# A change to a kernel

A Trainium2 kernel in raw Bass. Each change is traced through the code before it is run; then its result is given, and at the end why.

## The inputs

From the reference program:

~~~python
D_MODEL = 1024
BATCH = 1
SEQ = 256
DEPTH = 1
DEC_BATCH = 8
DEC_SEQ = 1
PAST_LEN = 2048
PAGE_SIZE = 128
N_MEM = 256
CHUNK = 128
A_GROUPS = 4
A_GROUP_DIM = 128
A_WIDTH = A_GROUPS * A_GROUP_DIM
B_PAIRS = ((128, 1), (512, 4), (2048, 16))
B_HEADS_PER_GROUP = 4
B_HEADS = B_HEADS_PER_GROUP * len(B_PAIRS)
B_HEAD_DIM = 64
B_WIDTH = B_HEADS * B_HEAD_DIM
B_OUT = B_HEADS_PER_GROUP * B_HEAD_DIM
BAND_BLOCK = 128
C_HEADS = 4
C_HEAD_DIM = 128
C_WIDTH = C_HEADS * C_HEAD_DIM
N_BRANCH = 3
REL_BUCKETS = 32
REL_MAX_DIST = 2048
N_EXPERTS = 32
TOP_K = 4
D_FF = D_MODEL
SWIGLU_LIMIT = 7.0
SWIGLU_ALPHA = 1.702
MOE_BLOCK = 128
EPS = 1e-6
NEG_INF = -1e30
IN_SPLITS = (B_WIDTH, 2 * B_WIDTH, 3 * B_WIDTH, 3 * B_WIDTH + A_WIDTH, 3 * B_WIDTH + 2 * A_WIDTH, 3 * B_WIDTH + 2 * A_WIDTH + C_WIDTH)
IN_WIDTH = 3 * B_WIDTH + 2 * A_WIDTH + C_WIDTH + N_BRANCH * D_MODEL
kernel_name = 'hybrid_gmlp_dilated_moe_step'
~~~

The reference program's inputs, by name, type and shape:

~~~text
x_prompt: float32 [1, 256, 1024]
x_sample: float32 [8, 1, 1024]
cache_win0_kv: float32 [1, 8, 128, 2, 4, 64]
cache_win1_kv: float32 [1, 8, 512, 2, 4, 64]
cache_win2_kv: float32 [1, 8, 2048, 2, 4, 64]
cache_mem_kv: float32 [1, 8, 256, 2, 4, 128]
mem_prompt: float32 [1, 256, 1024]
rel_bias: float32 [32, 12]
norm_mix: float32 [1, 1024]
norm_mem: float32 [1, 1024]
w_in: float32 [1, 1024, 6912]
ln_v_g: float32 [1, 512]
ln_v_b: float32 [1, 512]
w_spatial: float32 [1, 4, 128, 128]
b_spatial: float32 [1, 4, 128]
w_mem_kv: float32 [1, 1024, 1024]
w_branch_a: float32 [1, 512, 1024]
w_branch_b: float32 [1, 256, 1024]
w_branch_c: float32 [1, 512, 1024]
w_out: float32 [1, 1024, 1024]
norm_ffn: float32 [1, 1024]
w_router: float32 [1, 1024, 32]
b_router: float32 [1, 32]
w_gate_up: float32 [1, 32, 1024, 2048]
b_gate_up: float32 [1, 32, 2048]
w_down: float32 [1, 32, 1024, 1024]
b_down: float32 [1, 32, 1024]
norm_final: float32 [1024]
~~~

## The kernel

This version passes the check below. Parts that the changes do not touch are left out, as marked.

~~~python
import math
from contextlib import ExitStack
import concourse.bass as bass
import numpy as np
from concourse import mybir
F32 = mybir.dt.float32
BF16 = mybir.dt.bfloat16
I32 = mybir.dt.int32
U32 = mybir.dt.uint32
ALU = mybir.AluOpType
ACT = mybir.ActivationFunctionType
AX = mybir.AxisListType
P = 128
D = 1024
KD = D // P
SEQ = 256
NS = 8
NT = SEQ + NS
TILES = ((0, 128), (128, 128), (256, NS))
PAIRS = ((128, 1), (512, 4), (2048, 16))
NG = len(PAIRS)
HPG = 4
# ... lines 23 to 31 left out
E = 32
# ... lines 33 to 39 left out
SLOTS = 64
# ... lines 41 to 45 left out
HALF = NS // 2
# ... lines 47 to 49 left out
PAIRED = KD // 2
PARTS = 3
# ... lines 52 to 95 left out
def schedule():
# ... lines 97 to 110 left out
    for n in range(len(units) + 2):
# ... lines 112 to 115 left out
        if 1 <= n <= len(units):
            s += [("turn", n - 1, units[n - 1])]
# ... lines 118 to 124 left out
            s += [("svb", VALUE_ROUNDS[n]), ("svc", VALUE_ROUNDS[n])]
        if n in ROUND_TURNS:
            s += [("svbt", ROUND_TURNS[n]), ("svct", ROUND_TURNS[n])]
    for br in "cb":
        for m in range(KD):
            s += [("p", br, m), ("g", br, m)]
            if br == "b" and m < 4:
# ... lines 132 to 138 stand in the diff
LAST_USE = {("kc", 3): 0, ("vc", 1): 1, ("q", 3): 2, ("k", 1): 3, ("k", 5): 4, ("v", 1, 0): 5, ("v", 1, 1): 6, ("qc", 3): 7,
            ("zv", 1): 8, ("zu", 3): 9}
for _n, _br in enumerate("acb"):
    LAST_USE[("g", _br, 3)] = 10 + 3 * _n
    LAST_USE[("p", _br, 7)] = 11 + 3 * _n
    LAST_USE[("g", _br, 7)] = 12 + 3 * _n
# ... lines 145 to 151 stand in the diff
    steps = schedule()
    job = {s: n for n, s in enumerate([s for s in steps if s[0] in ROTATING])}
    last_job = {n: job[s] + 1 for s, n in LAST_USE.items()}
    caches = [I[f"cache_win{g}_kv"] for g in range(NG)]
    with ExitStack() as ctx:
        def sb(name, shape, dt=F32):
            return ctx.enter_context(nc.sbuf_tensor(name, shape, dt))
        def sem(name):
            return ctx.enter_context(nc.semaphore(name))
# ... lines 161 to 181 left out
        q_parts = scratch[0:PARTS * E, 3584:4224].bitcast(BF16)
# ... lines 183 to 186 left out
        merged = sb("merged", [P, KD, NT])
        memT = merged[:, :, 0:NM]
        x1 = sb("x1", [P, 3, D])
# ... lines 190 to 193 left out
        kvt = sb("kvt", [P, 2 * 3 * BW])
# ... lines 195 to 208 left out
        ident, triu, before, flip, valid = (sq[:, 0:P], sq[:, P:2 * P], sq[:, 2 * P:3 * P], sq[:, 3 * P:4 * P],
                                            sq[:, 4 * P:4 * P + 3])
# ... lines 211 to 217 left out
        g_mix, g_mem, g_ffn = vec[:, 0:KD], vec[:, KD:2 * KD], vec[:, 2 * KD:3 * KD]
# ... lines 219 to 246 left out
        wr = sb("wr", [P, KD, E])
        br = sb("br", [P, E])
        flat_qk = qk[:, :, :].rearrange("p a b -> p (a b)")
        xr = flat_qk[:, 0:3 * D].rearrange("p (t c) -> p t c", t=3)
# ... lines 251 to 255 left out
        xparts = kvt[:].bitcast(BF16).rearrange("p (a t c) -> p a t c", a=PARTS, t=3)
# ... lines 257 to 262 left out
        sel_p = bT_all[:, 648:744].bitcast(BF16).rearrange("p (t s) -> p t s", t=3)
# ... lines 264 to 270 left out
        lg = small[:, 0:96].rearrange("p (t e) -> p t e", t=3)
        mx8 = small[:, 96:120].rearrange("p (t e) -> p t e", t=3)
# ... lines 273 to 277 left out
        ex = small[:, 880:976].rearrange("p (t e) -> p t e", t=3)
# ... lines 279 to 288 left out
        psum = ctx.enter_context(nc.psum_tensor("psum", [P, 8 * 512], F32))
        bank = [psum[:, n * 512:(n + 1) * 512] for n in range(4)]
        wide = [psum[:, (4 + 2 * n) * 512:(6 + 2 * n) * 512] for n in range(2)]
        p_h, p_hT, p_y, p_x = psum[:, 0:1024], psum[:, 1024:2048].rearrange("p (k s) -> p k s", k=KD), wide[0][:, 0:512], wide[0][:, 512:1024]
# ... lines 293 to 298 left out
        s_sq, s_vecr, s_wsp, s_rel, s_sels, s_lnw, s_bsp, s_w00 = (sem("in_" + n) for n in (
            "square", "vectors", "wsp", "rel", "sample", "lnw", "bsp", "w00"))
        s_router_in, s_gfin_in, s_brow_in, s_grow_in = sem("in_router"), sem("in_gfin"), sem("in_brow"), sem("in_g_ffn_row")
        s_mem_in = [sem(f"in_mem{t}") for t in range(2)]
        s_x_in, s_xagain = sem("in_x"), sem("in_x_again")
        s_block_in = [sem(f"block_in{n}") for n in range(4)]
        s_chunk_in = [sem(f"chunk_in{n}") for n in range(CHUNKS)]
        s_used = sem("chunks_used")
        s_job = sem("job_done")
        s_taken = [sem(f"taken{n}") for n in range(3)]
        s_done = {n: sem("ready_" + n) for n in (
            "ones", "vec", "wspT", "rel_aug", "hrow", "sbias", "xn", "memn", "memT", "xT", "kcT", "kvc", "q", "k", "v", "ktok", "qc",
            "qs", "vts", "sdiag", "selfb", "sk", "va", "vraw", "uT", "aT", "sexp", "sprob", "parmax", "bs", "cs", "th", "merged",
            "masks", "posm", "bexp", "lgs")}
        s_hstore, s_hank, s_kv_in, s_kv_used, s_out = sem("hankel_stored"), sem("in_hankel"), sem("kv_in"), sem("kv_used"), sem("out")
        s_kvin = [sem(f"kv_in{n}") for n in range(KEYS)]
        s_qzero, s_qhi, s_qrest, s_qmid, s_qlow, s_qspread, s_qspreadc, s_qread = (
            sem("sample_q_" + n) for n in ("zeroed", "high", "rest", "mid", "low", "spread", "spread_c", "read"))
        s_valin = [sem(f"values_in{n}") for n in range(HALF)]
        s_kvout, s_kvcout, s_vaout = sem("out_kv"), sem("out_memkv"), sem("out_chunk_v")
        s_copy = sem("out_shift")
        s_score, s_max, s_exp, s_prob, s_turned, s_pt, s_mixed, s_mixout = (sem("att_" + n) for n in (
            "scores", "max", "exp", "probs", "turned", "probs_t", "mixed", "out"))
        s_ss, s_ms, s_rt, s_rs = sem("sum_squares"), sem("mean_square"), sem("root"), sem("inv_root")
        s_tmax, s_texp = sem("top_shifted"), sem("top_exp")
        s_accout, s_ylast = sem("experts_summed"), sem("last_y_tok")
        s_dve, s_act = sem("dve_step"), sem("act_step")
        s_p, s_pg, s_selb, s_gath, s_xf, s_gu, s_h, s_hturn, s_silu, s_actv, s_ytok, s_gturn, s_gT, s_scat, s_acc, s_y = (
            sem("moe_" + n) for n in ("select", "gated_select", "bias_select", "gathered", "x_rows", "gate_up", "h", "h_turned", "silu",
                                      "act", "y_tok", "g_turned", "gT", "scattered", "added", "y"))
# ... lines 329 to 335 stand in the diff
            eng.wait_ge(s_taken[job[s] % 3], job[s] // 3 + 1)
        block = ctx.enter_context(nc.Block())
        @block.sync
        def _(sp):
            with nc.allow_non_contiguous_dma(reason="small vectors"):
                for t in range(2):
                    sp.dma_start(mem_tok[:, t, :], I["mem_prompt"][0, t * P:(t + 1) * P, :]).then_inc(s_mem_in[t], 16)
                sp.dma_start(x1[:, 0:2, :], I["x_prompt"][0].rearrange("(t p) c -> p t c", p=P)).then_inc(s_x_in, 16)
                sp.dma_start(x1[0:NS, 2, :], I["x_sample"][:, 0, :]).then_inc(s_x_in, 16)
            copies = []
            for b in range(NS):
                copies.append((2, slice(b, b + 1)))
                if b == 3:
                    copies.append((1, slice(0, 4)))
            copies += [(1, slice(4, 8)), (0, slice(0, 8))]
# ... lines 351 to 359 left out
            for n, (name, src) in enumerate(blocks):
# ... lines 361 to 365 left out
                if name == "gc1":
                    sp.wait_ge(s_mixed, 2 * (CH + HPG))
                    sp.dma_start(x1[:, 0:2, :], I["x_prompt"][0].rearrange("(t p) c -> p t c", p=P)).then_inc(s_xagain, 16)
                    sp.dma_start(x1[0:NS, 2, :], I["x_sample"][:, 0, :]).then_inc(s_xagain, 16)
                    sp.wait_ge(s_kvcout, 16)
                    sp.dma_start(brow, I["b_gate_up"][0]).then_inc(s_brow_in, 16)
                    sp.dma_start(g_row, I["norm_ffn"].to_broadcast([P, D])).then_inc(s_grow_in, 16)
# ... lines 373 to 408 left out
            sp.wait_ge(s_done["posm"], 1)
# ... lines 410 to 415 left out
            sp.dma_start(O[0][0, 0:P], x1[:, 0, :]).then_inc(s_out, 16)
            sp.wait_ge(s_fin, 2)
            sp.dma_start(O[0][0, P:2 * P], x1[:, 1, :]).then_inc(s_out, 16)
            sp.wait_ge(s_fin, 3)
            sp.dma_start(O[1][:, 0, :], x1[0:NS, 2, :]).then_inc(s_out, 16)
# ... lines 421 to 423 left out
        def _(pool):
# ... lines 425 to 427 left out
            with nc.allow_non_contiguous_dma(reason="small vectors"):
# ... lines 429 to 432 left out
                pool.dma_start(lnw[:, 0, :], I["ln_v_g"].to_broadcast([P, 512])).then_inc(s_lnw, 16)
                pool.dma_start(lnw[:, 1, :], I["ln_v_b"].to_broadcast([P, 512])).then_inc(s_lnw, 16)
                pool.dma_start(bsp.rearrange("p g i -> p (g i)"),
                              I["b_spatial"].rearrange("d g i -> d (g i)").to_broadcast([P, AG * P])).then_inc(s_bsp, 16)
                pool.dma_start(w00[:], I["w_spatial"][:, :, 0, 0].to_broadcast([P, AG])).then_inc(s_w00, 16)
                pool.dma_start(wr[:], I["w_router"][0].rearrange("(k p) e -> p k e", p=P)).then_inc(s_router_in, 16)
                pool.dma_start(br[:], I["b_router"].to_broadcast([P, E])).then_inc(s_router_in, 16)
# ... lines 440 to 446 left out
            def stream(a, b, rows_b, rows_c, landed):
# ... lines 448 to 451 left out
                for n, rows in enumerate(rows_c):
                    pool.dma_start(rows, src if len(rows_c) == 1 else src[:, n:n + 1, :]).then_inc(landed, 16)
# ... lines 454 to 457 left out
            def values(b):
                if b < 2:
                    pool.wait_ge(s_kv_used, NS - 1 + b)
                elif b == 2:
                    pool.wait_ge(s_vaout, 16)
                    pool.wait_ge(s_job, job[("sp", AG - 1)] + 1)
                    pool.wait_ge(s_done["lgs"], 1)
# ... lines 465 to 477 left out
            for a, rows in ((0, k_tok), (1, v_tok)):
                for g, (w, _) in enumerate(PAIRS):
                    c = slice(g * 256, (g + 1) * 256)
                    first = 0 if w >= SEQ else 1
                    dst = O[2 + g][0, 0, :, a].rearrange("(t p) h c -> p t (h c)", p=P)
                    pool.dma_start(dst, rows[:, first:2, c]).then_inc(s_kvout, 16)
                    pool.dma_start(O[6 + g][0, :, w - 1, a].rearrange("b h c -> b (h c)"), rows[0:NS, 2, c]).then_inc(s_kvout, 16)
# ... lines 485 to 488 left out
            pool.wait_ge(s_done["va"], 1)
            pool.dma_start(O[9][0, :, 0].rearrange("b g c -> b (g c)"), va[0:NS, 2, :]).then_inc(s_vaout, 16)
            pool.wait_ge(s_done["lgs"], 1)
            nc.gpsimd.partition_all_reduce(smax[:], samp[:], P, bass.bass_isa.ReduceOp.max).then_inc(s_done["parmax"], 1)
            for b in range(2, NS):
                values(b)
            pool.wait_ge(s_job, job[("rt",)] + 1)
            nc.gpsimd.memset(y_tok, 0.0).then_inc(s_yzero, 1)
            nc.gpsimd.memset(acc[:], 0.0).then_inc(s_acczero, 1)
# ... lines 498 to 504 left out
        def _(pe):
            def mm(out, lhsT, rhs, start=True, stop=True, **kw):
                return nc.tensor.matmul(out, lhsT, rhs, start=start, stop=stop, **kw)
            def turn(out, in_, n):
                return nc.tensor.transpose(out, in_, ident[0:n, 0:n])
# ... lines 510 to 526 left out
            pe.wait_ge(s_done["ones"], 2)
            for s in steps:
# ... lines 529 to 551 left out
                elif kind == "memT":
                    k, = a
                    pe.wait_ge(s_done["memn"], 1)
                    for t in range(2):
                        last = turn(o[:, t * P:(t + 1) * P], mem_tok[:, t, k * P:(k + 1) * P], P)
                elif kind == "xT":
                    k, = a
                    pe.wait_ge(s_done["xn"], 1)
# ... lines 560 to 603 left out
                elif kind == "selfb":
                    pe.wait_ge(s_done["sdiag"], 1)
                    last = mm(o[:, 0:NS * NH], ones[0:NS, :], sdiag[:].rearrange("p b h -> p (b h)"))
                elif kind == "skb":
# ... lines 608 to 615 left out
                    mm(spread_b[b % 2][:, 512:BW], spread, q_parts[:, 512:BW]).then_inc(s_qspread, 1)
                elif kind == "skc":
# ... lines 618 to 620 left out
                    mm(spread_c, pick_b[:, b:b + 1].to_broadcast([PARTS * E, P]), q_parts[:, BW:BW + 512]).then_inc(s_qspreadc, 1)
# ... lines 622 to 644 left out
                elif kind == "vat":
                    pe.wait_ge(s_done["va"], 1)
# ... lines 647 to 652 left out
                elif kind == "p":
                    br_, m = a
                    if br_ == "a":
                        pe.wait_ge(s_done["aT"], 1 + AG)
# ... lines 657 to 667 left out
                elif kind == "score":
# ... lines 669 to 671 left out
                    if what == "C":
                        mm(wide[0][:, 0:NM], qcT[:, h, t * P:(t + 1) * P], kcT[:, h, :]).then_inc(s_score, 1)
# ... lines 674 to 712 left out
                elif kind == "ssum":
                    pe.wait_ge(s_done["sexp"], 2)
                    last = mm(o[:, 0:NS * (NH + 2 * CH)], ones[:], samp[:])
                elif kind == "svb":
                    r, = a
                    if r == 0:
                        pe.wait_ge(s_done["sprob"], 1)
# ... lines 720 to 722 left out
                    for g in range(NG):
                        for i in range(HALF):
                            last = mm(o[32 * i:32 * i + HPG, 0:HPG * HD], pb[:, r * HALF + i, g, :], v_b[i][:, g, :], g == 0, g == NG - 1)
                elif kind == "svc":
                    r, = a
                    pc = sC.rearrange("p (b t h) -> p b t h", b=NS, t=2)
                    for t in range(2):
                        for i in range(HALF):
                            rows = v_c[i][0][:, t, :] if len(v_c[i]) == 1 else v_c[i][t][:, 0, :]
                            last = mm(o[32 * i:32 * i + CH, 0:CH * CD], pc[:, r * HALF + i, t, :], rows, t == 0, t == 1)
                elif kind in ("svbt", "svct"):
                    r, = a
                    taken(pe, kind[:3], r)
                    c0, cn = (0, 2) if kind == "svbt" else (HPG * HD, CH)
                    rows = 32 * (HALF - 1) + HPG
                    for i in range(cn):
                        last = turn(o[:, i * P:i * P + rows], mixed_s[:, c0 + i * P:c0 + (i + 1) * P], rows)
                elif kind == "wo":
                    t, n = a
                    pe.wait_ge(s_done["merged"], 3 * KD)
# ... lines 743 to 751 stand in the diff
                    n, = a
                    taken(pe, "wos", n)
                    last = mm(o[0:NS, :], sample_sum, sample_part[:, n, :])
# ... lines 755 to 769 stand in the diff
                    taken(pe, "rt")
                    for t, (t0, tn) in enumerate(TILES):
                        last = mm(o[0:tn, t * E:(t + 1) * E], lgT[:, t0:t0 + tn], quarters)
                elif kind == "pos":
                    pe.wait_ge(s_done["masks"], 1)
                    for t in range(3):
                        for u in range(t + 1):
                            mm(o[:, t * E:(t + 1) * E], before_b[:] if u == t else ones_b[:], mskb[:, u, :], u == 0, u == t)
                    for t in range(3):
# ... lines 779 to 794 stand in the diff
                    pe.wait_ge(s_acc, n32 * KD + 2 * (j - 1))
                cs = slice(j * P, (j + 1) * P)
                mm(p_a[j % 2][0], y_upper[:, cs], gT[0:SLOTS, :])
                mm(p_a[j % 2][1], y_lower[:, cs], gT[SLOTS:2 * SLOTS, :]).then_inc(s_scat, 1)
            def turn_gates():
                for t, (t0, tn) in enumerate(TILES):
                    last = turn(p_gT[:, t0:t0 + tn], sel_g[0:tn, t, :], tn)
                last.then_inc(s_gturn, 1)
            def column_pair(out, stationary, left, right, first, final):
                mm(out[0:SLOTS], stationary, left, first, final, skip_group_check=True)
                return mm(out[SLOTS:2 * SLOTS], stationary, right, first, final, skip_group_check=True)
# ... lines 806 to 812 stand in the diff
                    for n in range(len(job) - 3, len(job)):
                        pe.wait_ge(s_taken[n % 3], n // 3 + 1)
                with pe.Fori(0, E) as i:
                    n33 = b * (E + 1) + i
                    n32 = b * E + i
                    for k in range(KD):
                        if k == 0:
# ... lines 820 to 835 left out
                        if k == PAIRED + 1:
                            pe.wait_ge(s_selb, n32 + 1)
                            for n in range(2):
                                column_pair(p_h[:, n * 512:(n + 1) * 512], sel_b[0:PARTS * E, 0:SLOTS], bias[0:PARTS * E, n * 512:(n + 1) * 512],
                                            bias[0:PARTS * E, D + n * 512:D + (n + 1) * 512], False, False)
# ... lines 841 to 844 left out
                    for half in range(2):
                        pe.wait_ge(s_h, n32 * 2 + (half + 1))
                        for k in range(half * PAIRED, (half + 1) * PAIRED):
                            first = k // 4 * 4 * P + k % 4
                            last = turn(p_hT[:, k, :], h_tok[:, first:first + 4 * P - 3:4], P)
                        last.then_inc(s_hturn, 1)
                    gather(n33 + 2)
# ... lines 852 to 865 left out
            with pe.If(flag > SLOTS):
# ... lines 867 to 869 left out
            def turn_sums(t):
                t0, tn = TILES[t]
                for k in range(KD):
                    mm(joined[t][0:tn, k * P:(k + 1) * P], acc[:, k, t0:t0 + tn], ident, k % 4 == 0, False, skip_group_check=True)
            def last_expert(t):
                t0, tn = TILES[t]
                mm(joined[t][0:tn, 0:512], gT[0:SLOTS, t0:t0 + tn], y_upper, False, True, skip_group_check=True)
                mm(joined[t][0:tn, 512:1024], gT[SLOTS:2 * SLOTS, t0:t0 + tn], y_lower, False, True,
# ... lines 878 to 886 stand in the diff
        @block.vector
        def _(dve):
            done = [0]
            def seq(ins):
                done[0] += 1
                ins.then_inc(s_dve, 1)
                dve.wait_ge(s_dve, done[0])
            def rms_scale(r, n, count):
# ... lines 895 to 900 stand in the diff
            rms_scale(stat[:, 0:2], D, 2)
            dve.wait_ge(s_rt, 1)
            seq(V.reciprocal(stat[:, 0:2], stat[:, 0:2]))
            for t in range(2):
                ins = V.tensor_scalar(mem_tok[:, t, :], mem_tok[:, t, :], stat[:, t:t + 1], None, ALU.mult)
                if t == 0:
                    seq(ins)
            ins.then_inc(s_done["memn"], 1)
            for s in steps:
# ... lines 910 to 922 left out
                elif kind == "wsp":
                    ready()
                    V.tensor_tensor(wspT, o.rearrange("p (g i) -> p g i", g=AG),
                                        triu.unsqueeze(1).to_broadcast([P, AG, P]), ALU.mult).then_inc(free, 1)
                    V.tensor_copy(pick_b[:], quarters[0:PARTS * E, 0:NS])
# ... lines 928 to 931 left out
                elif kind == "memT":
                    k, = a
                    ready()
                    V.tensor_scalar(memT[:, k, :], o[:, 0:NM], g_mem[:, k:k + 1], None, ALU.mult).then_inc(free, 1)
                elif kind == "xn":
# ... lines 937 to 943 left out
                    ins.then_inc(s_done["xn"], 1)
                elif kind == "xT":
                    k, = a
                    ready()
                    V.tensor_scalar(hT[:, k, :], o[:, 0:NT], g_mix[:, k:k + 1], None, ALU.mult).then_inc(free, 1)
                elif kind == "q":
                    ready()
                    V.tensor_scalar(qT[:, a[0], :], o[:, 0:NT], B_SCALE, None, ALU.mult).then_inc(free, 1)
# ... lines 952 to 959 left out
                elif kind in ("qs", "qcs"):
# ... lines 961 to 964 left out
                    if kind == "qcs":
# ... lines 966 to 969 left out
                        V.tensor_tensor(sdiag[:], ident[0:NS, 0:NS].unsqueeze(2).to_broadcast([NS, NS, NH]),
                                        slog[:].unsqueeze(1).to_broadcast([NS, NS, NH]), ALU.mult).then_inc(s_done["sdiag"], 1)
                elif kind == "qrest":
                    dve.wait_ge(s_qhi, 1)
                    V.tensor_tensor(qs, qs, q_parts[0:NS, :], ALU.subtract).then_inc(s_qrest, 1)
                elif kind == "qlow":
                    dve.wait_ge(s_qmid, 1)
                    V.tensor_tensor(q_parts[2 * E:2 * E + NS, :], qs, q_mid, ALU.subtract).then_inc(s_qlow, 1)
# ... lines 978 to 985 left out
                elif kind == "sdot":
# ... lines 987 to 989 left out
                    V.tensor_tensor(prod[:, 0:BW], kv_b[b % KEYS].rearrange("p g c -> p (g c)"), spread_b[b % 2], ALU.mult).then_inc(s_qread, 1)
# ... lines 991 to 993 left out
                    V.tensor_tensor(prod.rearrange("p (t c) -> p t c", t=2), kv_c[b % KEYS], spread_c.unsqueeze(1).to_broadcast([P, 2, 512]),
                                    ALU.mult).then_inc(s_qread, 1)
# ... lines 996 to 998 left out
                elif kind == "norm_v":
# ... lines 1000 to 1015 left out
                    dve.sem_inc(s_done["va"], 1)
                elif kind == "vat":
# ... lines 1018 to 1022 left out
                    V.tensor_tensor(t3, o[:, 0:AG * NS].rearrange("p (g b) -> p g b", g=AG),
                                        w00[:].unsqueeze(2).to_broadcast([P, AG, NS]), ALU.mult).then_inc(free, 1)
                    own()
                    seq(V.tensor_tensor(t3, t3, bsp[:, :, 0:1].to_broadcast([P, AG, NS]), ALU.add))
                    V.tensor_tensor(uT[:, :, SEQ:NT], uT[:, :, SEQ:NT], t3, ALU.mult).then_inc(s_done["aT"], 1)
                elif kind == "sp":
# ... lines 1029 to 1031 left out
                    V.tensor_tensor(t2, o[:, 0:SEQ].rearrange("p (t i) -> p t i", t=2),
                                        bsp[:, g, :].unsqueeze(1).to_broadcast([P, 2, P]), ALU.add).then_inc(free, 1)
                    own()
                    seq(V.tensor_tensor(uT[:, g, 0:SEQ], uT[:, g, 0:SEQ], tmp[1][:, 0:SEQ], ALU.mult))
                    dve.sem_inc(s_done["aT"], 1)
                elif kind == "slog":
# ... lines 1038 to 1040 left out
                    dve.sem_inc(s_done["lgs"], 1)
                elif kind == "stop":
                    dve.wait_ge(s_done["parmax"], 1)
# ... lines 1044 to 1057 left out
                    dve.sem_inc(s_done["lgs"], 1)
                elif kind == "ssum":
# ... lines 1060 to 1074 left out
                    dve.sem_inc(s_done["sprob"], 1)
# ... lines 1076 to 1095 left out
                elif kind == "score":
# ... lines 1097 to 1099 left out
                    if what == "C":
                        seq(V.tensor_reduce(m, wide[0][:, 0:NM], AX.X, ALU.max))
                        V.tensor_scalar(m, m, -C_SCALE, None, ALU.mult).then_inc(s_max, 1)
                    else:
# ... lines 1104 to 1106 left out
                        V.tensor_scalar(m, m, -1.0, None, ALU.mult).then_inc(s_max, 1)
# ... lines 1108 to 1114 left out
                    V.tensor_scalar(pv, pv, r, None, ALU.mult).then_inc(s_prob, 1)
# ... lines 1116 to 1124 left out
                elif kind == "g":
# ... lines 1126 to 1130 left out
                    V.scalar_tensor_tensor(tmp[i % 2], th[i % 2][:], 1.0, o[:, 0:NT], ALU.add, ALU.mult).then_inc(s_taken[n % 3], 1)
                    dve.wait_ge(s_taken[n % 3], n // 3 + 1)
                    if br_ == "a":
                        if m == 0:
                            taken(dve, "kct", 1)
                        V.tensor_scalar(merged[:, m, :], tmp[i % 2], 0.5, None, ALU.mult).then_inc(s_done["merged"], 1)
                    else:
                        seq(V.scalar_tensor_tensor(merged[:, m, :], tmp[i % 2], 0.5, merged[:, m, :], ALU.mult, ALU.add))
                        dve.sem_inc(s_done["merged"], 1)
                elif kind in ("wo", "woz"):
                    t, n2 = a if kind == "wo" else (2, a[0])
                    tn = TILES[t][1]
                    cs = slice(n2 * 512, (n2 + 1) * 512)
# ... lines 1144 to 1146 left out
                    V.tensor_tensor(x1[0:tn, t, cs], x1[0:tn, t, cs], o[0:tn, :], ALU.add).then_inc(free, 1)
                    own()
                    V.tensor_tensor(xr[0:tn, t, cs], x1[0:tn, t, cs], g_row[0:tn, cs], ALU.mult).then_inc(s_xq, 1)
                elif kind == "xt":
                    t, n2 = a
                    t0, tn = TILES[t]
                    if n2 == 0:
                        ready()
                        ks = slice(0, KD if t == 2 else 4)
                        V.tensor_copy(rowsT[:, ks, t0:t0 + tn], o[:, 0:ks.stop * tn].rearrange("p (k t) -> p k t", t=tn)).then_inc(free, 1)
                elif kind == "scale":
                    g, = a
                    cs = slice(24, 26) if g == 0 else slice(26, 27)
                    dve.wait_ge(s_ss, (9, 11)[g])
                    seq(V.tensor_tensor(stat[:, cs], stat[:, cs.start + 8:cs.stop + 8], stat[:, cs.start + 11:cs.stop + 11], ALU.add))
                    V.tensor_scalar(stat[:, cs], stat[:, cs], 1.0 / D, EPS, ALU.mult, ALU.add).then_inc(s_ms, 1)
                    dve.wait_ge(s_rt, 4 + g)
                    V.reciprocal(stat[:, cs], stat[:, cs]).then_inc(s_scale, 1)
                elif kind == "rest":
                    t, = a
                    tn = TILES[t][1]
                    dve.wait_ge(s_xhi, NORMED[t] + 1)
                    dve.wait_ge(s_job, job[("xt", t, 0 if t == 2 else 1)] + 1)
# ... lines 1170 to 1180 stand in the diff
                        dve.wait_ge(s_kvout, 16 * 12)
                        V.memset(xparts[0:PARTS * E, 0, 2, :], 0.0)
                        V.memset(small[:, 0:880], 0.0)
                        V.memset(lowest[0:SLOTS, :], -3.4028234663852886e38)
# ... lines 1185 to 1190 stand in the diff
                    elif part == 3:
                        dve.wait_ge(s_bmid, 2)
                        V.tensor_tensor(bias[2 * E:3 * E, 0:2 * D], brow, flat_qk.bitcast(BF16)[0:E, 0:2 * D], ALU.subtract).then_inc(s_bias, 1)
                elif kind == "lg":
                    ready()
                    dve.wait_ge(s_router_in, 32)
                    dve.wait_ge(s_scale, 2)
                    for t, (_, tn) in enumerate(TILES):
                        ins = V.scalar_tensor_tensor(lg[0:tn, t, :], o[0:tn, t * E:(t + 1) * E], stat[0:tn, 24 + NORMED[t]:25 + NORMED[t]],
                                                     br[0:tn, :], ALU.mult, ALU.add)
                        if t < 2:
                            seq(ins)
                    ins.then_inc(free, 1)
                    own()
                elif kind == "top":
# ... lines 1206 to 1212 stand in the diff
                                        idf[:, :, 0:TOPK].unsqueeze(2).to_broadcast([P, 3, E, TOPK]), ALU.is_equal))
# ... lines 1214 to 1219 stand in the diff
                    for n in range(1, PARTS):
                        seq(V.tensor_copy(posm[n * E:n * E + NS, 2, :], posm[0:NS, 2, :]))
            def count_over():
                n = job[("pos",)]
                seq(V.tensor_reduce(most, bank[n % 3][0:1, 3 * E:4 * E], AX.X, ALU.max))
                V.tensor_copy(over[:], most).then_inc(s_taken[n % 3], 1)
                dve.wait_ge(s_taken[n % 3], n // 3 + 1)
                dve.sem_inc(s_done["posm"], 1)
            def gate_weights():
                dve.wait_ge(s_texp, 1)
                seq(V.tensor_tensor(gw, ex, msk, ALU.mult))
                seq(V.tensor_reduce(gsum, gw, AX.X, ALU.add))
                seq(V.reciprocal(gsum, gsum))
                seq(V.tensor_tensor(gw, gw, gsum.unsqueeze(2).to_broadcast([P, 3, E]), ALU.mult))
                seq(V.tensor_scalar(gws[:], gw, 1.0 / ALPHA, None, ALU.mult))
# ... lines 1235 to 1237 left out
                V.tensor_copy(gate_slots[:, :, :, 0, :], gw.unsqueeze(2).to_broadcast([P, 3, 2, E])).then_inc(s_pg, 1)
            def select_p(b, e):
                first = iota[:, b * SLOTS:(b + 1) * SLOTS] if isinstance(b, int) else iota[:, bass.ds(b * SLOTS, SLOTS)]
                place = posm[:, :, e:e + 1] if isinstance(e, int) else posm[:, :, bass.ds(e, 1)]
                V.tensor_tensor(sel_p, first.unsqueeze(1).to_broadcast([P, 3, SLOTS]), place.to_broadcast([P, 3, SLOTS]),
                                ALU.is_equal).then_inc(s_p, 1)
            def add_up(n32, j):
                dve.wait_ge(s_scat, n32 * PAIRED + (j + 1))
                for c, part in ((j, 0), (PAIRED + j, 1)):
                    V.tensor_tensor(acc[:, c, :], p_a[j % 2][part], acc[:, c, :], ALU.add).then_inc(s_acc, 1)
            def one_pass(b):
                if not isinstance(b, int):
# ... lines 1250 to 1255 stand in the diff
                with dve.Fori(0, E) as i:
                    n33 = b * (E + 1) + i
                    n32 = b * E + i
                    dve.wait_ge(s_p, n33 + 1)
                    dve.wait_ge(s_gturn, n32 + 1)
                    V.tensor_tensor(sel_g.rearrange("p t (a s) -> p t a s", a=2), sel_p.unsqueeze(2).to_broadcast([P, 3, 2, SLOTS]),
                                    gws[:, :, bass.ds(i, 1)].unsqueeze(3).to_broadcast([P, 3, 2, SLOTS]), ALU.mult).then_inc(s_pg, 1)
                    V.tensor_copy(sel_b[0:PARTS * E, 0:SLOTS],
                                  expert_row[:, bass.ds(i, 1)].to_broadcast([PARTS * E, SLOTS])).then_inc(s_selb, 1)
# ... lines 1265 to 1269 left out
                    for half in range(2):
                        hs = slice(half * 512, (half + 1) * 512)
                        dve.wait_ge(s_gu, n32 * 2 + (half + 1))
                        V.tensor_scalar(h_tok[:, hs], p_h[:, hs], LIMIT, lowest[:, 0:1], ALU.min, ALU.max).then_inc(s_h, 1)
                    for half in range(2):
                        ks = slice(half * PAIRED, (half + 1) * PAIRED)
                        dve.wait_ge(s_silu, n32 * 2 + (half + 1))
                        V.scalar_tensor_tensor(actT[:, ks, :], p_hT[:, ks, SLOTS:2 * SLOTS], 1.0, silu[:, ks, :], ALU.add,
                                               ALU.mult).then_inc(s_actv, 1)
# ... lines 1279 to 1281 left out
            with dve.If(flag > SLOTS):
# ... lines 1283 to 1292 left out
            def finish(t):
# ... lines 1294 to 1296 left out
                V.scalar_tensor_tensor(x1[0:tn, t, :], x1[0:tn, t, :], stat[0:tn, 28 + t:29 + t], gfin[0:tn, :], ALU.mult,
                                       ALU.mult).then_inc(s_fin, 1)
# ... lines 1299 to 1309 left out
        def _(act):
# ... lines 1311 to 1334 left out
            for s in steps:
# ... lines 1336 to 1393 left out
                elif kind == "stop":
                    act.wait_ge(s_done["lgs"], 2)
                    A.activation(samp[:], samp[:], ACT.Exp).then_inc(s_done["sexp"], 1)
                    A.activation(sself[:], sself[:], ACT.Exp).then_inc(s_done["sexp"], 1)
# ... lines 1398 to 1418 left out
                elif kind == "g":
# ... lines 1420 to 1422 left out
                    if i >= 2:
                        act.wait_ge(s_done["merged"], i - 1)
# ... lines 1425 to 1446 left out
                elif kind == "hi":
# ... lines 1448 to 1450 left out
                    act.wait_ge(s_xq, 4 if t != 1 else 6)
                    A.activation(xparts[0:tn, 0, t, :], xr[0:tn, t, :], ACT.Copy, scale=stat[0:tn, 24 + NORMED[t]:25 + NORMED[t]]).then_inc(s_xhi, 1)
                elif kind == "rest":
                    t, = a
                    tn = TILES[t][1]
                    act.wait_ge(s_xrest, NORMED[t] + 1)
                    if t == 2:
                        A.copy(xparts[E:E + NS, 0, 2, :], xr[0:NS, 2, :])
                    A.copy(xparts[0:tn, 1, t, :], xr[0:tn, t, :]).then_inc(s_xmid, 1)
# ... lines 1460 to 1462 left out
                elif kind == "bias":
                    part, = a
# ... lines 1465 to 1474 left out
                elif kind == "top":
                    act.wait_ge(s_tmax, 1)
                    A.activation(ex, ex, ACT.Exp).then_inc(s_texp, 1)
                    act.dma_start(gfin, I["norm_final"].rearrange("(a d) -> a d", a=1).to_broadcast([P, D])).then_inc(s_gfin_in, 16)
            def take_x(n33):
                act.wait_ge(s_gath, n33 + 1)
                A.copy(xg, p_x.rearrange("p (k s) -> p k s", k=KD)).then_inc(s_xf, 1)
# ... lines 1482 to 1484 left out
            def one_pass(b):
# ... lines 1486 to 1490 left out
                with act.Fori(0, E) as i:
# ... lines 1492 to 1494 left out
                    for half in range(2):
                        ks = slice(half * PAIRED, (half + 1) * PAIRED)
                        act.wait_ge(s_hturn, n32 * 2 + (half + 1))
                        A.activation(silu[:, ks, :], p_hT[:, ks, 0:SLOTS], ACT.Silu, scale=ALPHA).then_inc(s_silu, 1)
# ... lines 1499 to 1543 left out
~~~

## The check

Each version is built for the chip and then run in the instruction-level simulator with its race detector on. The run must end, and the outputs must be finite and agree with the reference within bounds. A version can fail by a data race, a semaphore race, a deadlock, NaN or inf, wrong values, a read of memory that it has not written, or a refusal by the build. The simulator fills memory that was never written with NaN and refuses most reads of bytes that still belong to an earlier tile.

## Change 1, to the kernel above

~~~diff
--- before.py
+++ after.py
@@ -132,7 +132,7 @@
                 s += [("bias", m)]
     s += [("wos", 0), ("wos", 1), ("wo", 0, 0), ("woz", 0), ("wo", 0, 1), ("woz", 1), ("scale", 0), ("hi", 2), ("hi", 0)]
     s += [("wo", 1, 0), ("xt", 2, 0), ("xt", 0, 0), ("rest", 2), ("wo", 1, 1), ("xt", 0, 1), ("xt", 1, 0), ("scale", 1), ("xt", 1, 1)]
-    s += [("rest", 0), ("hi", 1), ("lo", 2), ("rt",), ("rest", 1), ("lg",), ("top",), ("lo", 0), ("lo", 1), ("pos",)]
+    s += [("rest", 0), ("hi", 1), ("lo", 2), ("lo", 0), ("rt",), ("rest", 1), ("lg",), ("top",), ("pos",)]
     return s
 ROTATING = {"vec", "wsp", "rel", "sbias", "memT", "kc", "xT", "vc", "kct", "q", "k", "v", "vs", "vsz", "kt", "qc", "qs", "qcs", "vts",
             "selfb", "zv", "zvs", "zvz", "zu", "vat", "sp", "p", "g", "ssum", "svb", "svc", "svbt", "svct", "wos", "wo", "woz", "xt", "rt", "lg", "pos"}
@@ -145,7 +145,6 @@
 LAST_USE[("wo", 1, 0)] = 19
 LAST_USE[("wo", 1, 1)] = 20
 NORMED = {2: 0, 0: 1, 1: 2}
-ROWS_DONE = {("wo", 0, 0): 1, ("woz", 0): 2, ("wo", 0, 1): 3, ("woz", 1): 4, ("wo", 1, 0): 5, ("wo", 1, 1): 6}
 def build(nc, I, C, O):
     blocks = mixer_blocks(*(I[n] for n in ("w_in", "w_mem_kv", "w_branch_a", "w_branch_b", "w_branch_c", "w_out")))
     block_at = {name: n for n, (name, _) in enumerate(blocks)}
@@ -329,7 +328,7 @@
         s_yzero, s_bdown = sem("y_tok_zeroed"), sem("in_b_down")
         s_bhi, s_bmid, s_bias, s_bres = (sem("bias_" + n) for n in ("high", "mid", "done", "rest"))
         s_xq, s_scale, s_xhi, s_xrest, s_xmid, s_xlo = (sem("rows_" + n) for n in ("gained", "scale", "high", "rest", "mid", "low"))
-        s_acczero = sem("acc_zeroed")
+        s_acczero, s_router = sem("acc_zeroed"), sem("router_gained")
         s_iota = sem("iota")
         s_finj, s_fin, s_finT = sem("final_joined"), sem("final_rows"), sem("final_added")
         def taken(eng, *s):
@@ -743,9 +742,9 @@
                     last = row_tile(o, merged, weights(f"o{n}"), t, 512)
                 elif kind == "wos":
                     n, = a
-                    pe.wait_ge(s_done["merged"], 3 * KD)
                     w = weights(f"o{n}")
                     for k in range(KD):
+                        pe.wait_ge(s_done["merged"], 2 * KD + k + 1)
                         r = slice(k % 4 * E, (k % 4 + 1) * E)
                         last = mm(o[r, :], merged[:, k, NT - E:NT], w[:, k, :], k < 4, k >= 4)
                 elif kind == "woz":
@@ -755,15 +754,19 @@
                 elif kind == "xt":
                     t, n = a
                     t0, tn = TILES[t]
-                    pe.wait_ge(s_xq, ROWS_DONE[("woz", 1) if t == 2 else ("wo", t, n)])
+                    for x in ((("woz", 0), ("woz", 1)) if t == 2 else (("wo", t, n),)):
+                        taken(pe, *x)
                     ks = range(KD) if t == 2 else range(4 * n, 4 * n + 4)
                     for i, k in enumerate(ks):
-                        last = turn(o[:, i * tn:(i + 1) * tn], xr[0:tn, t, k * P:(k + 1) * P], tn)
+                        last = turn(o[:, i * tn:(i + 1) * tn], x1[0:tn, t, k * P:(k + 1) * P], tn)
                 elif kind == "rt":
-                    pe.wait_ge(s_router_in, 32)
-                    for x in (("xt", 2, 0), ("xt", 0, 0), ("xt", 0, 1), ("xt", 1, 0), ("xt", 1, 1)):
+                    pe.wait_ge(s_router, 1)
+                    for x in (("xt", 2, 0), ("xt", 0, 0), ("xt", 1, 0)):
                         taken(pe, *x)
                     for k in range(KD):
+                        if k == 4:
+                            taken(pe, "xt", 0, 1)
+                            taken(pe, "xt", 1, 1)
                         r = slice(k % 4 * E, (k % 4 + 1) * E)
                         last = mm(o[r, 0:NT], wr[:, k, :], rowsT[:, k, :], k < 4, k >= 4)
                 elif kind == "lg":
@@ -779,16 +782,23 @@
                         last = mm(o[0:1, 3 * E:4 * E], ones_b[:, 0:1], mskb[:, t, :], t == 0, t == 2)
                 if kind in ROTATING:
                     last.then_inc(s_job, 1)
-            pe.wait_ge(s_xlo, 3)
-            def gather(count):
+            def rows_ready(t, n):
+                if t == 1:
+                    pe.wait_ge((s_xhi, s_xmid, s_xlo)[n], 3)
+                else:
+                    pe.wait_ge(s_xlo, 2)
+            def gather(count, first_time=False):
                 pe.wait_ge(s_p, count)
-                for k in range(KD):
-                    first = k // 2 * 2 * P + k % 2
-                    ks, out = slice(first, first + 2 * P - 1, 2), p_x[:, k * SLOTS:(k + 1) * SLOTS]
-                    for t in range(2):
-                        for n in range(PARTS):
-                            mm(out, xparts[:, n, t, ks], sel_p[:, t, :], t + n == 0, False)
-                    last = mm(out, xparts[0:PARTS * E, 0, 2, ks], sel_p[0:PARTS * E, 2, :], False, True)
+                last_part = (1, PARTS - 1)
+                for t, n in [(0, n) for n in range(PARTS)] + [(2, 0)] + [(1, n) for n in range(PARTS)]:
+                    if first_time:
+                        rows_ready(t, n)
+                    for k in range(KD):
+                        first = k // 2 * 2 * P + k % 2
+                        ks, out = slice(first, first + 2 * P - 1, 2), p_x[:, k * SLOTS:(k + 1) * SLOTS]
+                        rows = PARTS * E if t == 2 else P
+                        last = mm(out, xparts[0:rows, n, t, ks], sel_p[0:rows, t, :], (t, n, k) == (0, 0, 0), (t, n) == last_part,
+                                  skip_group_check=True)
                 last.then_inc(s_gath, 1)
             def scatter(n32, j):
                 if j >= 2:
@@ -806,7 +816,7 @@
             def one_pass(b):
                 if not isinstance(b, int):
                     pe.wait_ge(s_xf, b * (E + 1))
-                gather(b * (E + 1) + 1)
+                gather(b * (E + 1) + 1, isinstance(b, int))
                 if isinstance(b, int):
                     pe.wait_ge(s_pg, 1)
                     turn_gates()
@@ -878,9 +888,9 @@
                    skip_group_check=True).then_inc(s_finj, 1)
             pe.wait_ge(s_accout, 1)
             turn_sums(0)
-            turn_sums(1)
             pe.wait_ge(s_ylast, 1)
             last_expert(0)
+            turn_sums(1)
             last_expert(1)
             turn_sums(2)
             last_expert(2)
@@ -895,6 +905,11 @@
                 dve.wait_ge(s_ss, count)
                 nc.vector.tensor_scalar(r, r, 1.0 / n, EPS, ALU.mult, ALU.add).then_inc(s_ms, 1)
             V = nc.vector
+            def low_part(t):
+                tn = TILES[t][1]
+                dve.wait_ge(s_xmid, NORMED[t] + 1)
+                low = xparts[2 * E:2 * E + NS, 0, 2, :] if t == 2 else xparts[:, 2, t, :]
+                V.tensor_tensor(low, xr[0:tn, t, :], xparts[0:tn, 1, t, :], ALU.subtract).then_inc(s_xlo, 1)
             V.memset(ones[:], 1.0).then_inc(s_done["ones"], 1)
             seq(V.memset(stat[:], 1.0))
             V.memset(rel[REL_BUCKETS:REL_BUCKETS + 1, :], 1.0).then_inc(s_done["ones"], 1)
@@ -1170,11 +1185,7 @@
                     V.scalar_tensor_tensor(xr[0:tn, t, :], xr[0:tn, t, :], stat[0:tn, 24 + NORMED[t]:25 + NORMED[t]], xparts[0:tn, 0, t, :],
                                            ALU.mult, ALU.subtract).then_inc(s_xrest, 1)
                 elif kind == "lo":
-                    t, = a
-                    tn = TILES[t][1]
-                    dve.wait_ge(s_xmid, NORMED[t] + 1)
-                    low = xparts[2 * E:2 * E + NS, 0, 2, :] if t == 2 else xparts[:, 2, t, :]
-                    V.tensor_tensor(low, xr[0:tn, t, :], xparts[0:tn, 1, t, :], ALU.subtract).then_inc(s_xlo, 1)
+                    low_part(*a)
                 elif kind == "bias":
                     part, = a
                     if part == 0:
@@ -1185,6 +1196,8 @@
                         V.memset(lowest[SLOTS:2 * SLOTS, :], -LIMIT)
                         V.tensor_copy(before_b[:], before)
                         V.tensor_copy(ones_b[:], ones[:])
+                        dve.wait_ge(s_router_in, 32)
+                        V.tensor_tensor(wr[:], wr[:], g_ffn.unsqueeze(2).to_broadcast([P, KD, E]), ALU.mult).then_inc(s_router, 1)
                     elif part == 1:
                         dve.wait_ge(s_bhi, 1)
                         V.tensor_tensor(brow, brow, bias[0:E, 0:2 * D], ALU.subtract).then_inc(s_bres, 1)
@@ -1206,7 +1219,6 @@
                     for t in range(3):
                         seq(V.max(mx8[:, t, :], lg[:, t, :]))
                         seq(V.max_index(idx[:, t, :], mx8[:, t, :], lg[:, t, :]))
-                    V.tensor_tensor(ex, lg, mx8[:, :, 0:1].to_broadcast([P, 3, E]), ALU.subtract).then_inc(s_tmax, 1)
                     seq(V.tensor_scalar(idf, idx[:], 1.0, None, ALU.add))
                     dve.wait_ge(s_iota, 1)
                     seq(V.tensor_tensor(eq, iota[:, 0:E].unsqueeze(1).unsqueeze(3).to_broadcast([P, 3, E, TOPK]),
@@ -1214,6 +1226,7 @@
                     seq(V.tensor_reduce(msk, eq, AX.X, ALU.add))
                     seq(V.tensor_tensor(mskb[:], msk, valid.unsqueeze(2).to_broadcast([P, 3, E]), ALU.mult))
                     dve.sem_inc(s_done["masks"], 1)
+                    V.tensor_tensor(ex, lg, mx8[:, :, 0:1].to_broadcast([P, 3, E]), ALU.subtract).then_inc(s_tmax, 1)
                 elif kind == "pos":
                     ready()
                     seq(V.scalar_tensor_tensor(posm[:, :, 0:E], o[:, 0:3 * E].rearrange("p (t e) -> p t e", t=3), 1.0, mskb[:], ALU.add, ALU.mult))
@@ -1250,6 +1263,7 @@
                     dve.wait_ge(s_gath, b * (E + 1))
                 select_p(b, 0)
                 if isinstance(b, int):
+                    low_part(1)
                     gate_weights()
                     count_over()
                     dve.wait_ge(s_acczero, 1)
~~~

### Trace

1. Hunks in order.
 - schedule: `("lo", 0)` moves ahead of `("rt",)`; `("lo", 1)` leaves the steps.
 - `ROWS_DONE` goes.
 - `s_router` is added.
 - `wos` waits on `s_done["merged"]` per k.
 - `xt` waits on `taken` and turns `x1` instead of `xr`.
 - `rt` waits on `s_router`, and splits its `xt` waits at k == 4.
 - `pe.wait_ge(s_xlo, 3)` goes; `gather` is reordered to part-outer, with one start for bank `p_x`.
 - `turn_sums(1)` moves after `last_expert(0)`.
 - `low_part` is factored out and called for t = 1 after `select_p(b, 0)`.
 - `wr` is multiplied in place by `g_ffn` in bias part 0.
 - The `ex` subtraction moves behind the masks.

2. `wos`. Can PE read `merged[:, k, NT - E:NT]` too early? The a branch gives 8 increments, c 8, then b one per m, all from DVE in program order. Each c and b update passes through `seq`, which waits for completion before `sem_inc`. For k = 0 the wait is 17, which is b's m = 0; for k = 3 it is 20; for k = 7 it is 24, the old value. Only DVE increments, and `seq` waits before each `sem_inc`, so no other order can meet the wait. `wo` keeps its own 3*KD wait. The k < 4 starts each open a separate quadrant `r`, as before.

3. `xt` reading `x1`. The writer is `V.tensor_tensor(x1[0:tn, t, cs], ...).then_inc(free, 1)`, and `taken(pe, "wo", t, n)` waits for exactly that job's count. For t = 2 both `woz` jobs are awaited, covering 1024 columns. For (0, 1), k = 4..7 reads columns 512..1023, the half that `wo 0 1` wrote. While `xt 1 0` reads columns 0..511, DVE may write 512..1023 for `wo 1 1`: disjoint bytes. The reload DMAs into `x1` precede DVE's add. Its wait for them stands in left-out lines, but PE's read follows that add.

4. Later writers of `x1` against this read: the printed one is `finish`, after the whole expert pass, and PE's transposes have by then been consumed by `rt`. `rest` overwrites `xr`, which PE no longer reads; its `s_job` wait is now merely conservative.

5. Mathematics of the router. Before, `rowsT` held (x1·g)ᵀ; now it holds x1ᵀ, and the gain must sit in `wr`. `wr` is loaded as `"(k p) e -> p k e"`, and `g_ffn.unsqueeze(2).to_broadcast([P, KD, E])` multiplies row p, chunk k by column k of `g_ffn`. `g_mix[:, k:k + 1]` is applied to chunk k the same way, so the layout agrees. `lg` still multiplies by the row's inverse root. The experts' path keeps `xr` with `g_row`. So the product is algebraically unchanged, with fp32 rounding differences.

6. Is `g_ffn` filled and alive? Its slice of `vec` stands beside `g_mix` and `g_mem`; the fill and the allocation of `vec` are in left-out lines. The printed `memset(small[:, 0:880])` names another tensor. Nothing printed overwrites `vec`. This stays an unseen point, not a finding.

7. Order on `wr`. The pool DMAs for `wr` and `br` bring `s_router_in` to 32. DVE waits for 32, multiplies, and increments `s_router`; PE waits for 1. Both inputs start at partition 0 in SBUF, a legal fp32 operation. DVE does bias part 0 inside the b loop, long before PE's `rt`, and the pool DMAs are issued among its first instructions. No cycle arises.

8. `rt` halves. For k = 0..3 the needed columns of `rowsT` come from `xt 2 0` (all eight k), `xt 0 0` and `xt 1 0`. For k = 4..7 they need `xt 0 1` and `xt 1 1`, awaited at k == 4. The counts are per job, so the split is complete.

9. `gather` accumulation. `p_x` is `wide[0][:, 512:1024]`, one 512-column bank. The single start at (0, 0, 0) writes all 128 partitions. The Trainium skill's PSUM page says a starting matmul clears the bits of the whole bank over the quadrants it writes, and that a later matmul without the flag overwrites where the bit is clear. Thus k = 1..7 of (0, 0) overwrite, and n = 1, 2, then (2, 0), then t = 1 add. The old form's per-k starts would have wiped partial sums in this order; these do not. The last part stops every k, and `skip_group_check=True` is given. For t = 2, `rows` is 96 in both operands, as before. The matmul count is 7 × 8 = 56, the same set.

10. Reads of `xparts` in the first gather. For t = 0 the wait is `s_xlo` ≥ 2, met by `lo 2` and `lo 0` in DVE order; those waited `s_xmid` 1 and 2, and `rest` waited `s_xhi`. For t = 1, n = 0, 1, 2 wait for `s_xhi`, `s_xmid`, `s_xlo` at 3; tile 1 is the third in each order (2, 0, 1). Hence every part is ordered. Later gathers follow on the same PE stream.

11. Does that hang? PE's gather waits `s_p` 1; DVE issues `select_p(0, 0)` and then `low_part(1)`, which waits `s_xmid` 3. ACT reaches that after `s_xrest` 3, incremented by DVE's `rest 1` in the steps. None of them waits on PE's gather. `lo 0` placed earlier waits `s_xmid` 2, from ACT's `rest 0`, which precedes ACT's `hi 1`; DVE's `rest 0` is already issued. No cycle.

12. What may overwrite `xr[:, 1]` or `xparts` before the delayed `low_part(1)`? The newly earlier DVE writes are `posm` and `sel_p`. `sel_p` lies in `bT_all`, `xr` in `qk`, `xparts` in `kvt`. Where `posm` lies is left out. `count_over`, which signals `s_done["posm"]` to SP, still follows `low_part(1)`. ACT's `xg` write waits on `s_gath`, after `s_xlo` 3. The pool memsets wait only on `rt`, as before, when tile 1's low part was already unordered against them.

13. `ex`. `lg` is small 0:96, `mx8` 96:120, `ex` 880:976; the places of `idf`, `eq` and `msk` are not printed, so whether `eq` covers `lg` cannot be read off. The printed lines only show separate names. `s_tmax` now follows `masks`; ACT's `top` waits for it, and `gate_weights` waits `s_texp`. PE's `pos` does not need `ex`.

14. Tail. `turn_sums(1)` later on the same in-order PE stream writes `joined[1]`, and `last_expert(1)` still follows and adds. Delaying a write past `s_ylast` removes no ordering; `s_accout` still precedes it.

15. Weighing: no printed line yields a fault. The riskiest new access is PE's interleaved gather of tile 1, closed by `pe.wait_ge((s_xhi, s_xmid, s_xlo)[n], 3)` and the single bank start. The remaining doubts are unseen aliases of `vec`, `posm` and `eq`. The forecast is that the version passes.

Verdict before the run: it passes the check (chance of passing: 86 in 100).

### Result

The version passed the check. It also gave the right result on a Trainium2 chip.

## Why change 1 passed

A near version failed with a data race:

~~~text
RaceCondition: Single-core race (core 0)
READ(kvt) without proper synchronization with prior op WRITE(kvt) which is Activation instruction #134, but this READ is only synchronized with Activation instructions through #133.
Prior Instruction I-3659 : ACT TensorCopy wait:S[rows_rest]>=3 out=[dt.bfloat16@kvt_set+4096:[[9216, 128], [1, 1024]]] in=[dt.float32@qk_set+1024:[[3168, 128], [1, 1024]]]  update:S[rows_mid]++1
[cut]
~~~

From that version to this one:

~~~diff
--- before.py
+++ after.py
@@ -783,10 +783,15 @@
                 if kind in ROTATING:
                     last.then_inc(s_job, 1)
-            def gather(count, part=None):
+            def rows_ready(t, n):
+                if t == 1:
+                    pe.wait_ge((s_xhi, s_xmid, s_xlo)[n], 3)
+                else:
+                    pe.wait_ge(s_xlo, 2)
+            def gather(count, first_time=False):
                 pe.wait_ge(s_p, count)
                 last_part = (1, PARTS - 1)
                 for t, n in [(0, n) for n in range(PARTS)] + [(2, 0)] + [(1, n) for n in range(PARTS)]:
-                    if part:
-                        pe.wait_ge(s_xlo, part(t, n))
+                    if first_time:
+                        rows_ready(t, n)
                     for k in range(KD):
                         first = k // 2 * 2 * P + k % 2
@@ -812,5 +817,5 @@
                 if not isinstance(b, int):
                     pe.wait_ge(s_xf, b * (E + 1))
-                gather(b * (E + 1) + 1, (lambda t, n: 3 if (t, n) == (1, PARTS - 1) else 2) if isinstance(b, int) else None)
+                gather(b * (E + 1) + 1, isinstance(b, int))
                 if isinstance(b, int):
                     pe.wait_ge(s_pg, 1)
~~~

The riskiest place is the first `gather`. The change removes `pe.wait_ge(s_xlo, 3)` and moves `low_part(1)` behind `select_p(b, 0)`, so PE starts before tile 1's rows are finished. Tile 1 comes last in the loop, and each of its parts meets its own writer's count: `pe.wait_ge((s_xhi, s_xmid, s_xlo)[n], 3)`. Tile 1 is third in every one of these counts, since `NORMED` gives 2, 0, 1.

The near version waited for `s_xlo` at 2 for tile 1 except at n = 2. That covers only `lo 2` and `lo 0`, hence `s_xmid` at 2. The message names the ACT copy waiting `rows_rest` >= 3 and writing at `kvt_set+4096`; with 3 tiles of 1024 columns, (1·3 + 1)·1024 = 4096 is part 1 of tile 1. The reader is likely PE's n = 1 matmul, as the reading instruction is cut. Part 0 was probably covered through `s_p`, because DVE's `rest` for tile 1 had already waited on `s_xhi`.

The rule, from the message and the code, is that a read of another engine's write needs a wait that covers that writer, directly or through another engine's wait. Before the change, `s_xlo` at 3 supplied it, since `lo 1` waits `s_xmid` 3.

The reordered sums hold because only (0, 0, 0) starts. By the Trainium skill's PSUM page that clears the bank's bits, so the other k first overwrite and then add.

The trace in hindsight. The forecast was right. Step 10 decided it: it matched tile 1's parts 0, 1 and 2 with `s_xhi`, `s_xmid` and `s_xlo` at 3, the very wait whose absence made the near version race. Step 9 closed the accumulation; its 56 matmuls recount as 7 × 8. Steps 3, 6, 12 and 13 left points on omitted lines: the reload wait for `x1`, the filling of `vec`, and the places of `posm` and `eq`. The passing run and the right chip result show no harm from these points in this version; they do not show the omitted lines themselves.

To carry over. When one wait on the last stage is split so that a consumer may start earlier, check for each piece read that the new wait covers that piece's own writer, and is not just a count met by other tiles.
